# A change to a kernel

A Trainium2 kernel in raw Bass. Each change is traced through the code before it is run; then its result is given, and at the end why.

## The inputs

From the reference program:

~~~python
D_MODEL = 1024
BATCH = 1
SEQ = 256
DEPTH = 2
N_META = 16
Q_BLOCK = 128
ROPE_THETA = 500000.0
RMS_EPS = 1e-6
MLA_HEADS = 8
MLA_NOPE = 64
MLA_ROPE = 32
MLA_V = 64
MLA_Q_RANK = 384
MLA_KV_RANK = 256
DIFF_HEADS = 4
DIFF_DH = 64
DIFF_ROPE = DIFF_DH // 4
D_FF = -(-(8 * D_MODEL) // (3 * 256)) * 256
COL_Q_LAT = MLA_Q_RANK
COL_KV_LAT = MLA_KV_RANK
COL_K_ROPE = MLA_ROPE
COL_DIFF_Q = DIFF_HEADS * 2 * DIFF_DH
COL_DIFF_K = DIFF_HEADS * 2 * DIFF_DH
COL_DIFF_V = DIFF_HEADS * 2 * DIFF_DH
COL_GATE_A = D_MODEL
COL_GATE_B = D_MODEL
IN_COLS = COL_Q_LAT + COL_KV_LAT + COL_K_ROPE + COL_DIFF_Q + COL_DIFF_K + COL_DIFF_V + COL_GATE_A + COL_GATE_B
kernel_name = "hybrid_mla_diffattn_gated_block"
_drawn_inputs = setup_inputs
def setup_inputs(seed: int = 0) -> dict:
    key = jax.random.key(seed)
    ks = jax.random.split(key, 20)
    f32 = jnp.float32
    def w(k, shape, fan_in):
        return jax.random.normal(k, shape, f32) * (fan_in ** -0.5)
    def gain(k, shape):
        return 1.0 + 0.02 * jax.random.normal(k, shape, f32)
    return {
        "x": jax.random.normal(ks[0], (BATCH, SEQ, D_MODEL), f32),
        "meta_tokens": jax.random.normal(ks[1], (N_META, D_MODEL), f32),
        "norm_mix_pre": gain(ks[2], (DEPTH, D_MODEL)),
        "norm_mix_post": gain(ks[3], (DEPTH, D_MODEL)),
        "norm_ffn_pre": gain(ks[4], (DEPTH, D_MODEL)),
        "norm_ffn_post": gain(ks[5], (DEPTH, D_MODEL)),
        "w_in": w(ks[6], (DEPTH, D_MODEL, IN_COLS), D_MODEL),
        "mla_q_norm": gain(ks[7], (DEPTH, MLA_Q_RANK)),
        "mla_kv_norm": gain(ks[8], (DEPTH, MLA_KV_RANK)),
        "mla_w_uq": w(ks[9], (DEPTH, MLA_Q_RANK, MLA_HEADS * (MLA_NOPE + MLA_ROPE)), MLA_Q_RANK),
        "mla_w_ukv": w(ks[10], (DEPTH, MLA_KV_RANK, MLA_HEADS * (MLA_NOPE + MLA_V)), MLA_KV_RANK),
        "w_o_mla": w(ks[11], (DEPTH, MLA_HEADS * MLA_V, D_MODEL), MLA_HEADS * MLA_V),
        "diff_lambda": 0.1 * jax.random.normal(ks[12], (DEPTH, 4, DIFF_DH), f32),
        "diff_subln": gain(ks[13], (DEPTH, 2 * DIFF_DH)),
        "w_o_diff": w(ks[14], (DEPTH, DIFF_HEADS * 2 * DIFF_DH, D_MODEL), DIFF_HEADS * 2 * DIFF_DH),
        "w_out": w(ks[15], (DEPTH, D_MODEL, D_MODEL), D_MODEL),
        "w_gate_up": w(ks[16], (DEPTH, D_MODEL, 2 * D_FF), D_MODEL),
        "w_down": w(ks[17], (DEPTH, D_FF, D_MODEL), D_FF),
    }
def setup_inputs(seed=0):
    import zlib
    import numpy as np
    out = dict(_drawn_inputs(seed))
    spreads = {}
    factors = {'norm_ffn_post': 3.379,
     'mla_q_norm': 8.0,
     'mla_kv_norm': 7.302,
     'diff_lambda': 8.0,
     'diff_subln': 7.788}
    for name, (base, spread) in spreads.items():
        noise = np.random.default_rng([zlib.crc32(name.encode()), seed]).standard_normal(out[name].shape)
        drawn = base * np.exp(spread * noise) if base else spread * noise
        out[name] = __import__('jax').numpy.asarray(drawn.astype(out[name].dtype))
    for name, factor in factors.items():
        out[name] = (out[name] * factor).astype(out[name].dtype)
    return out
~~~

## The kernel

This version passes the check below. Parts that the changes do not touch are left out, as marked.

~~~python
import concourse.bass as bass
from concourse import mybir
from contextlib import ExitStack
import math
import numpy as np
P = 128
D_MODEL, SEQ, DEPTH, N_META = 1024, 256, 2, 16
TOK = SEQ + N_META
MLA_HEADS, NOPE, ROPE, MLA_V = 8, 64, 32, 64
Q_RANK, KV_RANK = 384, 256
DIFF_HEADS, DIFF_DH = 4, 64
DIFF_ROPE = DIFF_DH // 4
# ... lines 13 to 19 left out
QC, KVC = Q_RANK // P, KV_RANK // P
# ... lines 21 to 26 left out
RING, RAW, AHEAD, BANKS = 8, 4, 6, 4
EXTRA = 2
HI_AHEAD = AHEAD + 1
CH = [(0, 16), (16, 144), (144, 272)]
KEYS = [(0, 128), (128, 256), (256, 272)]
B0, B1, A0, A1 = 0, 272, 272, 416
HEAD_SUMS = 448
E_COLS = A0 + 2 * P
T_A0, T_B0, T_A1, T_B1, T_B2 = 0, 128, 256, 272, 400
PT_COLS = 416
UNITS = DIFF_HEADS + MLA_HEADS
MAPS = 2 * DIFF_HEADS + MLA_HEADS
PRODUCTS = DIFF_HEADS + MLA_HEADS // 2
# ... lines 40 to 48 stand in the diff
    return u + 1 if u < DIFF_HEADS else DIFF_HEADS + (u - DIFF_HEADS) // 2 + 1
def ends_product(u):
    return u < DIFF_HEADS or (u - DIFF_HEADS) % 2 == 1
def token_chunks(t0):
    return [c for c in CH if c[0] >= t0]
NORMS = 7
PRE_MIX, NQ, NKV, NDIFF, POST_MIX, PRE_FFN, POST_FFN = range(NORMS)
# ... lines 56 to 58 left out
ENDS = {"lat": [1] * 6, "dq": [1] * 4, "dk": [1] * 4, "dv": [1] * 4, "uq": [2, 2, 2], "ukv": [4, 4],
        "gate": [1] * 16, "oa": [2] * 4, "ob": [2] * 4, "out": [1] * 8, "gu": [1] * (2 * FC),
# ... lines 61 to 78 left out
class Plan:
    def __init__(self):
# ... lines 81 to 83 left out
        for l in range(DEPTH):
            order = [(n, i) for n in ("lat", "dq", "dk") for i in range(len(ends_of(l, n)))] + TURNS
            order += [(n, i) for n in ("gate", "oa", "ob", "out", "gu", "down") for i in range(len(ends_of(l, n)))]
# ... lines 87 to 102 left out
        self.bank, self.before = [], []
# ... lines 104 to 129 left out
def build_trunk(nc: bass.Bass, xT, x_rows, first_weights, weights, lam_in, consts, gain_rows, out):
# ... lines 131 to 134 left out
    with ctx:
        base = -(-nc.sbuf_base // 32) * 32
        def place(at, tensors):
            made = []
            for name, shape, dt in tensors:
                size = int(np.prod(shape[1:])) * (2 if dt == bf16 else 4)
                made.append(nc.alloc_sbuf_tensor_at(name, shape, dt, offset=at))
                at += -(-size // 32) * 32
            return made, at
        (w_raw, w_hi, w_lo, x_sb, hh, hl, y, rstd_h, rstd_q, acc, sq, rc_d, rs_d, rc_q, rs_q,
         cst, identb, maskb, small, pm_room, tres), at = place(base, [
# ... lines 146 to 155 left out
        (e_second,), _ = place(base + 4 * ((RAW + 2 * RING) * SLOT + GAIN_COLS + 4 * KC * TOK + 2 * TOK), [("e_second", [P, 2, A1], f32)])
# ... lines 157 to 159 left out
        lat_tmp_at = at - 4 * 3 * TOK
# ... lines 161 to 163 left out
        att0 = at
        (q_t, dqk, v_tok, gates), at = place(att0, [
            ("q_t", [P, MLA_HEADS, TOK], f32), ("dqk_t", [P, 8, TOK], f32),
            ("v_tok", [P, 3, 1024], f32), ("gates", [P, 16, TOK], f32)])
        gates_last_at = at - 4 * TOK
        k_t = nc.alloc_sbuf_tensor_at("k_t", [P, MLA_HEADS, TOK], f32, offset=base + 4 * ((RAW + 2 * RING) * SLOT + GAIN_COLS + 3 * KC * TOK))
        lat_at = at
        (lat_hi, lat_lo), at = place(lat_at, [("lat_hi", [P, QC + KVC, TOK], f32r), ("lat_lo", [P, QC + KVC, TOK], f32r)])
        (e_t, pt, ptm), _ = place(lat_at, [("e_t", [P, 2, E_COLS], f32), ("pt", [P, 2, N_META + PT_COLS], f32), ("ptm", [P, UNITS, 16], f32)])
        assert _ <= at
        v_at = at
        (kv_t, dv_t), at = place(v_at, [("kv_t", [P, MLA_HEADS, TOK], f32), ("dv_t", [P, DIFF_HEADS, TOK], f32)])
        (am_hi, am_lo, od), _ = place(v_at, [("am_hi", [P, 4, TOK], f32r), ("am_lo", [P, 4, TOK], f32r),
                                             ("od", [P, DIFF_HEADS, TOK], f32)])
        assert _ <= at
        (b_t,), at = place(at, [("b_t", [P, 4, TOK], f32)])
        (pt_a,), _ = place(base + 4 * ((RAW + 2 * RING) * SLOT + GAIN_COLS + 4 * KC * TOK + 6 * TOK), [("pt_a", [P, 2, N_META + PT_COLS], f32)])
        (pt_b0,), _ = place(lat_at + 4 * (2 * E_COLS + 2 * (N_META + PT_COLS) + 16 * UNITS), [("pt_b0", [P, N_META + PT_COLS], f32)])
        assert _ <= lat_at + 4 * 10 * TOK
        (pt_b1,), _ = place(lat_tmp_at + 4 * TOK, [("pt_b1", [P, N_META + PT_COLS], f32)])
        moved = nc.dram_tensor("moved", (DEPTH * len(MOVED) * A1, P), f32).ap()
# ... lines 185 to 229 left out
        def sem(name):
            return ctx.enter_context(nc.semaphore(name))
        piece_in = [sem(f"piece_in{q}") for q in range(len(PIECES))]
        rows_in, row_squared = sem("rows_in"), sem("row_squared")
        piece_hi, piece_lo = sem("piece_hi"), sem("piece_lo")
        raw_in = [sem(f"raw_in{i}") for i in range(RAW)]
        x_in = [sem(f"x_in{q}") for q in range(5)]
        id_in, tables_in, mask_in, lam_loaded, out_done = (sem(n) for n in ("id_in", "tables_in", "mask_in", "lam_loaded", "out_done"))
        hi_ready, lo_ready = sem("hi_ready"), sem("lo_ready")
        pe_done, tile_free, act_free = sem("pe_done"), sem("tile_free"), sem("act_free")
        dve_step = sem("dve_step")
        warm_ready, const_ready, lam_ready, lam_exp = sem("warm_ready"), sem("const_ready"), sem("lam_ready"), sem("lam_exp")
        sq_ready, sq_added = sem("sq_ready"), sem("sq_added")
        norm_sum, norm_std, norm_rec, norm_bc, norm_ready = (sem(n) for n in ("norm_sum", "norm_std", "norm_rec", "norm_bc", "norm_ready"))
        r_ready, h_hi, h_lo = sem("r_ready"), sem("h_hi_ready"), sem("h_lo_ready")
        lat_ready_hi = sem("lat_hi_ready")
        rope_in, rope_done, kr_ready, kr_copied = sem("rope_in"), sem("rope_done"), sem("kr_ready"), sem("kr_copied")
        k_copied, q_placed = sem("k_copied"), sem("q_placed")
        v_ready, v_copied = sem("v_ready"), sem("v_copied")
        v_padded, probs_padded = sem("v_padded"), sem("probs_padded")
# ... lines 250 to 256 stand in the diff
        od_summed = sem("od_summed")
        od_squared, od_ready, od_hi_ready, od_lo_ready = sem("od_squared"), sem("od_ready"), sem("od_hi_ready"), sem("od_lo_ready")
        sig_ready, mix_ready, mix_hi, mix_lo = sem("sig_ready"), sem("mix_ready"), sem("mix_hi"), sem("mix_lo")
        gain_rows_in, r_turned, r_tok_ready = sem("gain_rows_in"), sem("r_turned"), sem("r_tok_ready")
        r_sent = sem("r_sent")
        o_done, o_summed, o_biased, o_rooted, o_scaled, o_inverse, o_ready = (
            sem(n) for n in ("o_done", "o_summed", "o_biased", "o_rooted", "o_scaled", "o_inverse", "o_ready"))
        silu_done, ff_prod, ff_hi_ready, ff_lo_ready = sem("silu_done"), sem("ff_prod"), sem("ff_hi_ready"), sem("ff_lo_ready")
# ... lines 265 to 277 left out
        def maps_of(u):
            if u < DIFF_HEADS:
                return [(4, e_t[:, u % 2, :], 0), (5, e_second[:, u % 2, :], 2)]
            return [(4 + u % 2, e_t[:, u % 2, :], 0)]
        def probs_of(u):
            if u not in MOVED:
                return pt[:, u % 2, :]
            return pt_a[:, u % 2, :] if (u - MOVED[0]) // 2 % 2 == 0 else (pt_b0, pt_b1)[u % 2][:, :]
        def moved_rows(l, u):
            return moved[(moved_to(l, u) - 1) * A1:moved_to(l, u) * A1, :]
        def T0(l):
            return 0 if l < DEPTH - 1 else N_META
        def boundary_from(b):
            return N_META if b >= 2 * DEPTH - 1 else 0
        @block.sync
        def _(sp):
            def load(n, width, i=None, per=0):
                m = n if i is None else n + per * i
                if n >= FIRST + RAW:
                    sp.wait_ge(lo_ready, m - RAW + 1)
                src = weights[bass.ds(m * P, P), 0:width] if i is not None else weights[m * P:(m + 1) * P, 0:width]
                sp.dma_start(w_raw[:, n % RAW, 0:width], src).then_inc(raw_in[n % RAW], 16)
            for i, (a, b) in enumerate(PIECES):
                if a in (0, 1, 2, 4, 6):
                    q = X_OF[a]
                    xs = slice(GAIN_COLS + a * TOK if a else 0, GAIN_COLS + X_PARTS[q][1] * TOK)
                    sp.dma_start(x_sb[:, xs], xT[:, xs]).then_inc(x_in[q], 16)
                if i >= 2:
                    ws = slice(FIRST * P * a, FIRST * P * b)
                    sp.dma_start(w_first[:, ws], first_weights[:, ws]).then_inc(piece_in[i], 16)
# ... lines 308 to 310 left out
            sp.dma_start(x_tok[:, 1:3, :], x_rows[:, D_MODEL:].rearrange("p (c d) -> p c d", c=2)).then_inc(rows_in, 16)
            sp.dma_start(x_tok[0:N_META, 0, :], x_rows[0:N_META, 0:D_MODEL]).then_inc(rows_in, 16)
            load(7, SLOT)
            sp.dma_start(cst[:, 0:P], consts[:, 0:P]).then_inc(id_in, 16)
            sp.dma_start(cst[:, P:], consts[:, 512:C_ALL]).then_inc(tables_in, 16)
            sp.dma_start(stage, consts[:, P:512 + P].rearrange("p (a b) -> p a b", a=2)[:, :, 0:256]).then_inc(mask_in, 16)
            sp.dma_start(lam_raw, lam_in).then_inc(lam_loaded, 16)
            first = FIRST + RAW
            for l in range(DEPTH):
                d0 = plan.slot[l, "down", 0]
                end = d0 if l < DEPTH - 1 else plan.slots
                def send_probs(u):
# ... lines 323 to 340 stand in the diff
                    for j in range(RING):
                        load(first + j, SLOT, i, RING)
                for n in range(first + whole * RING, at):
                    load(n, SLOT)
# ... lines 345 to 351 stand in the diff
                    for j in range(RING):
                        load(first + j, SLOT, i, RING)
                for n in range(first + whole * RING, end):
                    load(n, SLOT)
                if l < DEPTH - 1:
                    with sp.Fori(0, KC // 2) as i:
                        for j in range(RING):
                            load(d0 + j, DOWN_SPLIT[j % 4] * P, i, RING)
                    first = d0 + 4 * KC
            sp.wait_ge(pe_done, plan.tile_done[plan.tile[DEPTH - 1, "out", KC - 1]])
            sp.dma_start(gain_bc[:, :], gain_rows).then_inc(gain_rows_in, 16)
            for c in range(2):
                for n in range(2):
                    cols = slice(n * HALF, (n + 1) * HALF)
                    sp.wait_ge(o_ready, 2 * c + n + 1)
                    sp.dma_start(out[c * P:(c + 1) * P, cols], o_tok[:, c, cols]).then_inc(out_done, 16)
            sp.wait_ge(out_done, 16 * 4)
        @block.scalar
        def _(act):
            def split(n, i=None, per=0):
                if n >= plan.slots:
                    return
                u, v = (0, 0) if i is None else (per * i, 4 * per * i)
                act.wait_ge(raw_in[n % RAW], 16 * (n // RAW) + v)
                if n >= RING:
                    act.wait_ge(pe_done, plan.slot_done[n - RING] + u)
                if i is None and n in key_rotary_slots:
                    raw, pair = key_rotary_weights(n)
                    act.activation(pair[:, :, 0:ROPE], raw, ACT.Copy).then_inc(hi_ready, 1)
                    return
                act.activation(w_hi[:, n % RING, :], w_raw[:, n % RAW, :], ACT.Copy).then_inc(hi_ready, 1)
# ... lines 383 to 401 left out
            def latent_eps(K):
                act.wait_ge(norm_std, K + 1)
                act.activation(eps_h, std[K % 2][:, 0:len(CH)], ACT.Square, scale=math.sqrt(EPS)).then_inc(eps_ready, 1)
            def latent(l, i):
                c0 = T0(l) if i < QC else 0
                t, K = plan.tile[l, "lat", i], NORMS * l + (NQ if i < QC else NKV)
# ... lines 408 to 414 stand in the diff
            def root(K, bank, width, t0, heads=1, col=0):
                act.wait_ge(norm_sum, K)
                if K >= 2:
                    act.wait_ge(norm_rec, K - 1)
                n = heads * len(token_chunks(t0))
                act.activation(std[K % 2][:, 0:n], ps[bank][:, col:col + n], ACT.Sqrt, bias=eps, scale=1.0 / width).then_inc(norm_std, 1)
# ... lines 421 to 469 left out
            for l in range(DEPTH):
# ... lines 471 to 473 left out
                for i in range(6):
                    if l or i:
                        split(S("lat") + i + HI_AHEAD)
# ... lines 477 to 484 left out
                for i in range(4):
                    split(S("dq") + i + HI_AHEAD)
# ... lines 487 to 490 left out
                for n in range(S("dq") + 4, S("dk") + 4):
                    split(n + HI_AHEAD)
                for st, i in TURNS:
                    split(S(st, i) + HI_AHEAD)
# ... lines 495 to 514 left out
                def exps(u):
                    if u - 2 in MOVED:
                        act.wait_ge(probs_turned, moved_to(l, u - 2))
                    for m, (bank, e, s) in enumerate(maps_of(u)):
                        act.wait_ge(negmax_ready, MAPS * l + first_map(u) + m + 1)
                        for part, (a, b) in enumerate(((B0, B1), (A0, A1))):
                            scale = DIFF_SCALE if u < DIFF_HEADS else pscale[:, part:part + 1]
                            last = act.activation(e[:, a:b], ps[bank][:, a:b], ACT.Exp, bias=mx[u % 2][:, s + part:s + part + 1],
                                                  scale=scale, accum_out=sm[u % 2][:, s + part:s + part + 1])
                        last.then_inc(exp_ready, 1)
                def hi_out(u):
                    if not ends_product(u):
                        return
                    act.wait_ge(pv_ready, PRODUCTS * l + products_to(u))
                    if u < DIFF_HEADS:
# ... lines 530 to 535 stand in the diff
                    act.wait_ge(pt_ready, turned_to(l, u))
                    b = u % 2
                    act.activation(pt[:, b, N_META:], ps[6][:, 0:PT_COLS], ACT.Copy).then_inc(pt_copied, 1)
                for i in range(16):
                    u = i - 4
                    if u < 0:
                        split(S("gate") + i + HI_AHEAD)
# ... lines 543 to 551 left out
                        elif l == 0:
                            act.wait_ge(meta_shift, 1)
                            act.activation(pm[:, 1, 0:128], pm[:, 0, 0:128], ACT.Exp, scale=pscale[0:16, 2:3])
                            act.activation(pm[:, 1, 128:256], pm[:, 0, 128:256], ACT.Exp, scale=DIFF_SCALE).then_inc(meta_exp, 1)
                        continue
                    exps(u)
                    if u >= 1:
# ... lines 559 to 567 stand in the diff
                        act.activation(ptm[0:16, :, :], ps[7][0:16, 256:256 + 16 * UNITS].rearrange("p (a b) -> p a b", a=UNITS), ACT.Copy).then_inc(meta_copied, 1)
                    if u == UNITS - 1:
                        act.activation(idle_act, eps, ACT.Sqrt)
                    if u == 5:
                        act.wait_ge(out_copied, PRODUCTS * l + DIFF_HEADS)
                        w = TOK - t0
                        act.activation(od_sq[:, 0:DIFF_HEADS * w].rearrange("p (a b) -> p a b", a=DIFF_HEADS), od[:, :, t0:], ACT.Square).then_inc(od_squared, 1)
                hi_out(MOVED[-1])
                pt_evac(UNITS - 1)
# ... lines 577 to 593 stand in the diff
                    if m < KC - 1:
                        emptied(act, t)
                        square(K, m, y[:, m, t0:], t0)
                    else:
                        act.wait_ge(pe_done, plan.tile_done[t])
                        square(K, m, ps[bank_of(t)][:, t0:TOK], t0)
                def mix_split(m):
                    act.wait_ge(mix_ready, KC * l + m + 1)
                    act.activation(hh[:, m, t0:], gates[:, 8 + m, t0:], ACT.Copy).then_inc(mix_hi, 1)
                split(S("ob") + HI_AHEAD)
                for i in range(4):
                    if i < 3:
                        split(S("ob") + i + 1 + HI_AHEAD)
                    mix_split(2 * i)
                    mix_split(2 * i + 1)
                for m in range(KC):
                    split(S("out") + m + HI_AHEAD)
# ... lines 611 to 614 left out
                def pair(j, i=None, first=False):
# ... lines 616 to 620 left out
                    split(s + HI_AHEAD, i, per)
# ... lines 622 to 627 left out
                    split(s + 1 + HI_AHEAD, i, per)
# ... lines 629 to 641 left out
                if l < DEPTH - 1:
                    for m in range(KC):
                        for j in range(4):
                            split(SD + 4 * m + j + HI_AHEAD)
# ... lines 646 to 650 left out
            for k in range(FC):
                split(SD + k + HI_AHEAD)
# ... lines 653 to 655 left out
                elif 6 <= k < 14:
                    b = k - 6
                    act.wait_ge(r_sent, 16 * 4)
                    rows = r_tok[32 * (b % 4):32 * (b % 4) + 32, b // 4, :].rearrange("p (m j) -> p m j", j=32)
                    act.dma_start(rows, tokens[b]).then_inc(r_tok_ready, 16)
# ... lines 661 to 670 left out
        def _(pool):
# ... lines 672 to 692 left out
            for l in range(DEPTH):
# ... lines 694 to 715 left out
                for p in (probs_of(MOVED[0]), probs_of(MOVED[1]), pt_b0, pt_b1):
                    ins = pool.memset(p[:, N_META + T_A1:].rearrange("p (c q) -> p c q", q=16)[:, ::(T_B2 - T_A1) // 16, :], 0.0)
                ins.then_inc(edges_padded, 1)
                if l == 0:
                    for u in range(UNITS):
                        if u - (2 if u not in MOVED else 4) in (0, 1, 4, 5):
                            pool.wait_ge(pv_ready, products_to(u - (2 if u not in MOVED else 4)))
                        if u >= UNITS - 2:
                            pool.wait_ge(pv_ready, DIFF_HEADS)
                        pool.tensor_copy(probs_of(u)[:, 0:N_META], ptm[:, u, :]).then_inc(meta_placed, 1)
# ... lines 726 to 729 left out
                for m in range(KC):
                    emptied(pool, plan.tile[l, "ob", m])
# ... lines 732 to 752 left out
        def _(dve):
# ... lines 754 to 760 left out
            def split(n, i=None, per=0):
                if n >= plan.slots:
                    return
                u = 0 if i is None else per * i
                dve.wait_ge(hi_ready, n + 1 + u)
                if i is None and n in key_rotary_slots:
                    raw, pair = key_rotary_weights(n)
                    dve.tensor_tensor(pair[:, :, ROPE:], raw, pair[:, :, 0:ROPE].bitcast(f32), ALU.subtract).then_inc(lo_ready, 1)
                    return
                dve.tensor_tensor(w_lo[:, n % RING, :], w_raw[:, n % RAW, :], w_hi[:, n % RING, :].bitcast(f32),
                                  ALU.subtract).then_inc(lo_ready, 1)
# ... lines 772 to 780 left out
            def evac(t, dst, factor, rows=slice(0, P), t0=0):
                dve.wait_ge(pe_done, plan.tile_done[t])
                dve.tensor_tensor(dst, ps[bank_of(t)][rows, t0:TOK], factor, ALU.mult).then_inc(tile_free, 1)
# ... lines 784 to 871 left out
            for l in range(DEPTH):
# ... lines 873 to 881 left out
                if l:
                    for i in range(5):
                        split(S("lat") + i + AHEAD)
# ... lines 885 to 892 left out
                split(S("lat") + (5 if l else 3) + AHEAD)
# ... lines 894 to 912 left out
                for st, base_c in (("dq", 0), ("dk", 4)):
# ... lines 914 to 917 left out
                    for i in range(4):
                        if l or st == "dk":
                            split(S(st) + i + AHEAD)
# ... lines 921 to 938 left out
                for st, i in TURNS:
                    if st != "ukv":
                        split(S(st, i) + AHEAD)
# ... lines 942 to 947 left out
                    elif st == "ukv":
                        for h in range(4 * i, 4 * i + 4):
                            evac(TL("ukv", h), kv_t[:, h, :], rstd_kv[:, :])
                            if h == 4 * i:
                                split(S(st, i) + AHEAD)
                    elif i == 0:
# ... lines 954 to 960 left out
                def negmax(u):
                    U = UNITS * l + u
                    if U >= 2:
                        dve.wait_ge(probs_ready, U - 1)
                    for m, (bank, _, s) in enumerate(maps_of(u)):
                        dve.wait_ge(scores_ready, MAPS * l + first_map(u) + m + 1)
                        dve.reduce_max(mx[u % 2][:, s:s + 1], ps[bank][:, B0:B1], AX.X)
                        v = step(dve.reduce_max(mx[u % 2][:, s + 1:s + 2], ps[bank][:, A0:A1], AX.X))
# ... lines 969 to 973 left out
                def probs(u):
# ... lines 975 to 979 left out
                    after(v)
                    v = step(dve.tensor_scalar(e[:, B0:B1], e[:, B0:B1], s[:, 0:1], None, ALU.mult))
                    ins = dve.tensor_scalar(e[:, A0:A1], e[:, A0:A1], s[:, 1:2], None, ALU.mult)
                    if u >= DIFF_HEADS:
                        ins.then_inc(probs_ready, 1)
                        if u in MOVED:
# ... lines 986 to 992 stand in the diff
                    dve.wait_ge(exp_ready, M + 2)
                    v = step(dve.reciprocal(s[:, 2:4], s[:, 2:4]))
                    after(v)
                    v = step(dve.tensor_scalar(s[:, 2:4], s[:, 2:4], neglam[:, l:l + 1], None, ALU.mult))
                    after(v)
                    for part, (a, b), done in ((1, (A0, A1), probs_first), (0, (B0, B1), probs_ready)):
                        dve.scalar_tensor_tensor(out=e[:, a:b], in0=e_second[:, u % 2, a:b], scalar=s[:, 2 + part:3 + part],
                                                 in1=e[:, a:b], op0=ALU.mult, op1=ALU.add).then_inc(done, 1)
                def out_part(u):
                    if u >= DIFF_HEADS and ends_product(u):
                        k = (u - DIFF_HEADS) // 2
                        dve.wait_ge(out_hi, MLA_HEADS // 2 * l + k + 1)
                        dve.tensor_tensor(am_lo[:, k, t0:], ps[7][:, t0:TOK], am_hi[:, k, t0:].bitcast(f32),
                                          ALU.subtract).then_inc(out_copied, 1)
                for i in range(16):
                    u = i - 4
                    if u < 0:
                        split(S("gate") + i + AHEAD)
# ... lines 1011 to 1029 left out
                            after(v)
                            dve.tensor_tensor(pm[:, 2, 128:192], pm[:, 2, 128:192], pm[:, 2, 192:256], ALU.add).then_inc(meta_probs, 1)
                        if i == 3:
                            negmax(0)
                        gate(i)
                        continue
                    if u:
# ... lines 1037 to 1049 stand in the diff
                dve.reciprocal(head_rec[:, 0:n], head_std[:, 0:n]).then_inc(norm_rec, 1)
                dve.wait_ge(norm_rec, K + 1)
# ... lines 1052 to 1057 stand in the diff
                    evac(TL("oa") + m, gates[:, m, t0:], gates[:, m, t0:], t0=t0)
                    if m in (4, 5):
                        for d in (2 * m - 8, 2 * m - 7):
# ... lines 1061 to 1068 stand in the diff
                    dve.tensor_tensor(hl[:, m, t0:], gates[:, 8 + m, t0:], hh[:, m, t0:].bitcast(f32), ALU.subtract).then_inc(mix_lo, 1)
# ... lines 1070 to 1077 stand in the diff
                mix_low(KC - 2)
                mix_low(KC - 1)
                def to_y(K, t, m):
                    if m < KC - 1:
                        dve.wait_ge(pe_done, plan.tile_done[t])
                    else:
                        dve.wait_ge(sq_ready, plan.sq0[K] + m + 1)
                    dve.tensor_copy(y[:, m, t0:], ps[bank_of(t)][:, t0:TOK]).then_inc(tile_free, 1)
                for m in range(KC):
                    split(S("out") + m + AHEAD)
# ... lines 1088 to 1091 left out
                split(S("gu") + AHEAD)
# ... lines 1093 to 1095 left out
                def pair(j, i=None, first=False):
# ... lines 1097 to 1100 left out
                    if not first:
                        split(s + AHEAD, i, RING)
                    for k, buf in ((0, gbuf), (1, ubuf)):
# ... lines 1104 to 1107 left out
                        if k == 0:
                            split(s + 1 + AHEAD, i, RING)
                    if not first:
                        lo_ff(j - 1, i)
                    if l == DEPTH - 1 and i is None and j >= 2:
                        for c in (2 * j - 4, 2 * j - 3):
                            dve.transpose(turned[:, c::KC, :], r[:, c, N_META:].rearrange("p (b i) -> p b i", i=32)).then_inc(r_turned, 1)
# ... lines 1115 to 1128 left out
                if l < DEPTH - 1:
                    for m in range(KC):
                        for j in range(4):
                            split(S("down") + 4 * m + j + AHEAD)
# ... lines 1133 to 1136 left out
            for k in range(FC):
                split(S("down") + k + AHEAD)
# ... lines 1139 to 1155 left out
        def _(pe):
            def slot_ready(n, i=None):
                pe.wait_ge(lo_ready, n + 1 + (0 if i is None else RING * i))
            def bank_free(t, i=None, per=0):
                if i is not None:
                    emptied(pe, t - BANKS, per * i)
                elif plan.before[t] is not None:
                    emptied(pe, plan.before[t])
            def block(t, n, at, width, hi, lo, t0, first, last, ahead=0):
                dst = ps[bank_of(t + ahead)][0:width, t0:TOK]
                wh, wl = (w[:, n % RING, at:at + width] for w in (w_hi, w_lo))
# ... lines 1167 to 1169 left out
            def tile(t, n, at, width, src, t0, i=None, per=0, inside=None):
                bank_free(t, i, per)
                for k, (a, b) in enumerate(src):
                    if inside and k in inside:
                        inside[k]()
                    mm = block(t, n, at + k * width, width, a, b, t0, k == 0, k == len(src) - 1, ahead=0 if i is None else per)
# ... lines 1176 to 1220 left out
            def key_rotary_tile(t, n, src):
                bank_free(t)
                pe.matmul(ps[bank_of(t)][0:2 * ROPE, 0:TOK], w_hi[:, n % RING, 0:2 * ROPE], src[0][0], start=True, stop=False)
                for k, (x_hi, x_lo) in enumerate(src):
                    at = 2 * ROPE * k
                    pe.matmul(ps[bank_of(t)][0:ROPE, 0:TOK], w_hi[:, n % RING, at:at + ROPE], x_lo, start=False, stop=False)
                    if k:
                        mm = pe.matmul(ps[bank_of(t)][0:2 * ROPE, 0:TOK], w_hi[:, n % RING, at:at + 2 * ROPE], x_hi, start=False, stop=k == KC - 1)
# ... lines 1229 to 1271 left out
            for l in range(DEPTH):
# ... lines 1273 to 1304 left out
                for st, i in TURNS:
# ... lines 1306 to 1309 left out
                    elif st == "uq":
# ... lines 1311 to 1351 left out
                def meta_transposes():
                    pe.wait_ge(meta_probs, 1)
                    for u in range(UNITS):
# ... lines 1355 to 1358 left out
                def scores(u):
                    U = UNITS * l + u
# ... lines 1361 to 1363 left out
                    for bank, (q_b, k) in zip(banks, qk(u, 144, 272)):
                        pe.matmul(bank[:, B0:B1], q_b, k, start=True, stop=False)
                    for bank, (q_a, k) in zip(banks, qk(u, 16, 144)):
                        pe.matmul(bank[:, A0:A1], q_a, k[:, 0:144], start=False, stop=False)
# ... lines 1368 to 1377 left out
                def transposes(u):
                    if u < DIFF_HEADS:
                        pe.wait_ge(probs_first, DIFF_HEADS * l + u + 1)
                    else:
                        pe.wait_ge(probs_ready, UNITS * l + u + 1)
                    if u == 0:
                        pe.wait_ge(probs_padded, l + 1)
                    else:
                        pe.wait_ge(pt_copied, turned_to(l, u) - 1)
                    e = maps_of(u)[0][1]
                    for end, src in ((T_A1 + 16, A0 + P), (T_A0 + P, A0), (T_B2 + 16, B0 + 2 * P), (T_B0 + P, B0), (T_B1 + P, B0 + P)):
                        if u < DIFF_HEADS and end == T_B2 + 16:
                            pe.wait_ge(probs_ready, UNITS * l + u + 1)
                        mm = pe.transpose(ps[6][:, end - P:end], e[:, src:src + P], ident)
# ... lines 1392 to 1398 stand in the diff
                        pe.wait_ge(out_copied, PRODUCTS * l + products_to(u) - 1)
                    if l == 0:
                        pe.wait_ge(meta_placed, u + 1)
                    if u < DIFF_HEADS:
                        parts = [(u, 0, P, P * u)]
                    else:
                        col = P * (DIFF_HEADS + (u - DIFF_HEADS) // 2)
                        parts = [(u - 1, 0, MLA_V, col), (u, MLA_V, P, col + MLA_V)]
                    first_at = 0 if l == 0 else N_META
                    for unit, a, b, col in parts:
                        pe.matmul(ps[7][a:b, first_at:TOK], v_tok[:, 0, col:col + b - a], probs_of(unit)[:, first_at:N_META + T_A1], start=True, stop=False)
                    for unit, a, b, col in parts:
                        pe.matmul(ps[7][a:b, 128:TOK], v_tok[:, 1, col:col + b - a], probs_of(unit)[:, N_META + T_A1:N_META + T_B2], start=False, stop=False)
                    for unit, a, b, col in parts:
                        mm = pe.matmul(ps[7][a:b, 256:TOK], v_tok[:, 2, col:col + b - a], probs_of(unit)[:, N_META + T_B2:], start=False, stop=True)
                    mm.then_inc(pv_ready, 1)
                for i in range(16):
# ... lines 1416 to 1418 left out
                        inside = {4: first_scores}
                    elif u == 0 and l == 0:
                        inside = {2: meta_transposes}
                    slot_ready(S("gate") + i)
                    tile(TL("gate") + i, S("gate") + i, 0, P, late, t0, inside=inside)
                    if u >= 0:
                        if u < UNITS - 1:
# ... lines 1426 to 1433 stand in the diff
                            transposes(u)
                    elif i < 3:
                        v_transposes(i)
                        if i == 2:
                            keys_ready()
                            if l == 0:
                                pe.wait_ge(const_ready, 2)
                                meta_rows()
                def first_output_tiles(src):
                    def chunk(m, k):
                        mm = block(TL("oa") + m, S("oa") + m // 2, (m % 2 * 4 + k) * P, P, *src[k], t0, k == 0, k == 3)
                        if k == 3:
                            mm.then_inc(pe_done, 1)
                    def heads_ready(k):
                        pe.wait_ge(out_copied, PRODUCTS * l + DIFF_HEADS + k + 1)
# ... lines 1449 to 1466 stand in the diff
                    bank_free(TL(st) + 1)
                    for k in range(4):
                        chunk_ready(k)
                        for m in range(2):
                            mm = block(TL(st) + m, S(st), (m * 4 + k) * P, P, *src[k], t0, k == 0, k == 3)
                            if k == 3:
# ... lines 1473 to 1475 left out
                for m in range(3, KC):
                    if m % 2 == 0:
                        slot_ready(S("oa") + m // 2)
                    tile(TL("oa") + m, S("oa") + m // 2, (m % 2) * 4 * P, P, src, t0)
                src = [(od_hi[:, k, t0:], od_lo[:, k, t0:]) for k in range(4)]
                two_half_tiles("ob", src, lambda k: pe.wait_ge(od_lo_ready, DIFF_HEADS * l + k + 1))
                for m in range(2, KC):
                    if m % 2 == 0:
                        slot_ready(S("ob") + m // 2)
                    tile(TL("ob") + m, S("ob") + m // 2, (m % 2) * 4 * P, P, src, t0)
# ... lines 1486 to 1517 left out
            def part(k, c, n):
                at, n0 = N_META + P * c, (d0 + k) % RING
                x_hi, x_lo = ff_hi[:, k, at:at + P], ff_lo[:, k, at:at + P]
# ... lines 1521 to 1546 left out
def rope_table(rot, rows, period):
# ... lines 1548 to 1552 left out
    for p0 in range(rows, P, period):
# ... lines 1554 to 1567 left out
def pack_weights(w_in, w_uq, w_ukv, w_oa, w_ob, w_out, w_gu, w_down):
# ... lines 1569 to 1573 left out
    def put(n, parts):
        at = 0
        for a in parts:
            packed[n, :, at:at + a.shape[1]] = a
            at += a.shape[1]
    for l in range(DEPTH):
        S = lambda name, i=0: plan.slot[l, name, i]
# ... lines 1581 to 1590 left out
        for h in range(MLA_HEADS):
            at = (h % 4) * KVC * P
            packed[S("ukv", h // 4), :, at:at + KVC * P] = blocks(w_ukv[l], 0, KVC, h * P, P)
        for i in range(16):
            put(S("gate") + i, [blocks(w_in[l], 0, KC, O_G + i * P, P)])
        for i in range(4):
            put(S("oa") + i, [blocks(w_oa[l], 0, 4, (2 * i + q) * P, P) for q in range(2)])
            put(S("ob") + i, [blocks(w_ob[l], 0, 4, (2 * i + q) * P, P) for q in range(2)])
# ... lines 1599 to 1642 left out
~~~

## The check

Each version is built for the chip and then run in the instruction-level simulator with its race detector on. The run must end, and the outputs must be finite and agree with the reference within bounds. A version can fail by a data race, a semaphore race, a deadlock, NaN or inf, wrong values, a read of memory that it has not written, or a refusal by the build. The simulator fills memory that was never written with NaN and refuses most reads of bytes that still belong to an earlier tile.

## Change 1, to the kernel above

~~~diff
--- before.py
+++ after.py
@@ -40,9 +40,12 @@
 def first_map(u):
     return 2 * u if u < DIFF_HEADS else u + DIFF_HEADS
 MOVED = range(DIFF_HEADS, UNITS - 2)
-MOVES = 4
+SENDS = 4
+FETCHES = 2
 def moved_to(l, u):
     return len(MOVED) * l + u - MOVED[0] + 1
+def pair_moved_to(l, u):
+    return len(MOVED) // 2 * l + (u - MOVED[0]) // 2 + 1
 def turned_to(l, u):
     return (UNITS - len(MOVED)) * l + (u if u < MOVED[0] else u - len(MOVED)) + 1
 def products_to(u):
@@ -250,7 +253,8 @@
         meta_half, meta_scores, meta_shift, meta_exp = (sem(n) for n in ("meta_half", "meta_scores", "meta_shift", "meta_exp"))
         meta_probs, meta_pt, meta_copied, meta_placed = sem("meta_probs"), sem("meta_pt"), sem("meta_copied"), sem("meta_placed")
         probs_first = sem("probs_first")
-        probs_turned, probs_sent, probs_landed, edges_padded = sem("probs_turned"), sem("probs_sent"), sem("probs_landed"), sem("edges_padded")
+        probs_turned, probs_landed, edges_landed, edges_padded = (sem(n) for n in ("probs_turned", "probs_landed", "edges_landed", "edges_padded"))
+        probs_sent = [sem(f"probs_sent{i}") for i in range(2)]
         scores_ready, negmax_ready, exp_ready, probs_ready = (sem(n) for n in ("scores_ready", "negmax_ready", "exp_ready", "probs_ready"))
         pt_ready, pt_copied, pv_ready, out_hi, out_copied = (sem(n) for n in ("pt_ready", "pt_copied", "pv_ready", "out_hi", "out_copied"))
         eps_ready = sem("eps_ready")
@@ -323,18 +327,18 @@
                     sp.wait_ge(probs_turned, moved_to(l, u))
                     to = moved_rows(l, u).rearrange("(b k) q -> k b q", k=32)
                     for g in range(4):
-                        sp.dma_start(to[:, :, 32 * g:32 * g + 32], e_second[32 * g:32 * g + 32, u % 2, :].rearrange("p (b q) -> p b q", q=32)).then_inc(probs_sent, 16)
+                        sp.dma_start(to[:, :, 32 * g:32 * g + 32], e_second[32 * g:32 * g + 32, u % 2, :].rearrange("p (b q) -> p b q", q=32)).then_inc(probs_sent[u % 2], 16)
                 def fetch_probs(u):
                     if u == MOVED[0]:
                         sp.wait_ge(edges_padded, l + 1)
                     if u >= MOVED[0] + 4:
                         sp.wait_ge(pv_ready, PRODUCTS * l + products_to(u - 4))
-                    sp.wait_ge(probs_sent, 16 * MOVES * moved_to(l, u))
+                    if moved_to(l, u) > 1:
+                        sp.wait_ge(probs_landed, 16 * FETCHES * (moved_to(l, u) - 1))
+                    sp.wait_ge(probs_sent[u % 2], 16 * SENDS * pair_moved_to(l, u))
                     p, rows = probs_of(u), moved_rows(l, u)
                     sp.dma_start(p[:, N_META + T_B0:].rearrange("p (c q) -> p c q", c=2)[:, :, 0:P], rows[B0:B0 + 2 * P, :].rearrange("(c k) q -> k c q", c=2)).then_inc(probs_landed, 16)
                     sp.dma_start(p[:, N_META + T_A0:N_META + T_A0 + P], rows[A0:A0 + P, :]).then_inc(probs_landed, 16)
-                    for at, row in ((T_A1, A0 + P), (T_B2, B0 + 2 * P)):
-                        sp.dma_start(p[0:16, N_META + at:N_META + at + 16], rows[row:row + 16, P - 16:]).then_inc(probs_landed, 16)
                 at = plan.slot[l, "gate", 14] + MOVED[0]
                 whole = (at - first) // RING
                 with sp.Fori(0, whole) as i:
@@ -345,7 +349,9 @@
                 for u in MOVED:
                     load(at + u - MOVED[0], SLOT)
                     send_probs(u)
-                    fetch_probs(u)
+                    if u > MOVED[0]:
+                        fetch_probs(u - 1)
+                fetch_probs(MOVED[-1])
                 first = at + len(MOVED)
                 whole = (end - first) // RING
                 with sp.Fori(0, whole) as i:
@@ -408,7 +414,7 @@
                 act.wait_ge(pe_done, plan.tile_done[t])
                 if l and i == 0:
                     act.wait_ge(pt_ready, turned_to(0, UNITS - 1))
-                    act.wait_ge(probs_landed, 16 * MOVES * moved_to(0, MOVED[-1]))
+                    act.wait_ge(probs_landed, 16 * FETCHES * moved_to(0, MOVED[-1]))
                 square(K, i if i < QC else i - QC, ps[bank_of(t)][:, c0:TOK], c0)
                 act.activation(lat_hi[:, i, c0:], ps[bank_of(t)][:, c0:TOK], ACT.Copy,
                                scale=gain[:, l, G_Q + i:G_Q + i + 1]).then_inc(lat_ready_hi, 1)
@@ -530,6 +536,16 @@
                         act.activation(od[:, u, t0:], ps[7][:, t0:TOK], ACT.Copy).then_inc(out_copied, 1)
                         return
                     act.activation(am_hi[:, (u - DIFF_HEADS) // 2, t0:], ps[7][:, t0:TOK], ACT.Copy).then_inc(out_hi, 1)
+                def fetch_edges(u):
+                    if u == MOVED[0]:
+                        act.wait_ge(edges_padded, l + 1)
+                    if u >= MOVED[0] + 4:
+                        act.wait_ge(pv_ready, PRODUCTS * l + products_to(u - 4))
+                    if moved_to(l, u) > 1:
+                        act.wait_ge(edges_landed, 16 * 2 * (moved_to(l, u) - 1))
+                    act.wait_ge(probs_sent[u % 2], 16 * SENDS * pair_moved_to(l, u))
+                    for at, row in ((T_A1, A0 + P), (T_B2, B0 + 2 * P)):
+                        act.dma_start(probs_of(u)[0:16, N_META + at:N_META + at + 16], moved_rows(l, u)[row:row + 16, P - 16:]).then_inc(edges_landed, 16)
                 def pt_evac(u):
                     if u in MOVED:
                         return
@@ -559,9 +575,11 @@
                         pt_evac(u - 1)
                     if 2 <= u < DIFF_HEADS + 2:
                         hi_out(u - 2)
-                    elif u - 3 in MOVED:
-                        hi_out(u - 3)
+                    elif u - 4 in MOVED:
+                        hi_out(u - 4)
                     split(S("gate") + i + HI_AHEAD)
+                    if u - 2 in MOVED:
+                        fetch_edges(u - 2)
                     if u == 0 and l == 0:
                         act.wait_ge(meta_pt, 1)
                         act.wait_ge(probs_padded, 1)
@@ -577,17 +595,24 @@
                 act.wait_ge(norm_sum, K0 + NDIFF)
                 n = head_blocks(l)
                 act.activation(head_std[:, 0:n], ps[6][:, HEAD_SUMS:HEAD_SUMS + n], ACT.Sqrt, bias=eps, scale=1.0 / (2 * DIFF_DH)).then_inc(norm_std, 1)
+                split(S("oa") + HI_AHEAD)
                 hi_out(UNITS - 1)
-                for q in range(4):
+                def sigmoids(q):
                     emptied(act, TL("gate") + 4 * q + 3)
                     act.activation(gates[:, 4 * q:4 * q + 4, t0:], gates[:, 4 * q:4 * q + 4, t0:], ACT.Sigmoid).then_inc(sig_ready, 1)
-                    if q % 2:
-                        split(S("oa") + q // 2 + HI_AHEAD)
-                for i in range(2, 4):
-                    split(S("oa") + i + HI_AHEAD)
-                    for d in range(2 * i - 4, 2 * i - 2):
+                def heads_hi(a, b):
+                    for d in range(a, b):
                         act.wait_ge(od_ready, DIFF_HEADS * l + d + 1)
                         act.activation(od_hi[:, d, t0:], od[:, d, t0:], ACT.Copy, scale=gsub[:, l:l + 1]).then_inc(od_hi_ready, 1)
+                sigmoids(0)
+                split(S("oa") + 1 + HI_AHEAD)
+                sigmoids(1)
+                heads_hi(0, 2)
+                split(S("oa") + 2 + HI_AHEAD)
+                heads_hi(2, 4)
+                sigmoids(2)
+                split(S("oa") + 3 + HI_AHEAD)
+                sigmoids(3)
                 def square_tile(K, t, m):
                     if m == KC - 2:
                         act.activation(idle_act, eps, ACT.Sqrt)
@@ -986,7 +1011,7 @@
                             after(v)
                             dve.wait_ge(probs_ready, UNITS * l + u + 1)
                             if u - 2 in MOVED:
-                                dve.wait_ge(probs_sent, 16 * MOVES * moved_to(l, u - 2))
+                                dve.wait_ge(probs_sent[u % 2], 16 * SENDS * pair_moved_to(l, u - 2))
                             dve.transpose(e_second[:, u % 2, :], e[:, 0:A1]).then_inc(probs_turned, 1)
                         return
                     step(ins)
@@ -1037,13 +1062,14 @@
                         negmax(u)
                     split(S("gate") + i + AHEAD)
                     probs(u)
-                    if u - 3 in MOVED:
-                        out_part(u - 3)
+                    if u - 4 in MOVED:
+                        out_part(u - 4)
                     gate(i)
                     if u == 6:
                         n = head_blocks(l)
                         dve.wait_ge(od_squared, l + 1)
                         dve.tensor_reduce(head_part[:, 0:n], od_sq[:, 0:32 * n].rearrange("p (b j) -> p b j", j=32), AX.X, ALU.add, apply_transpose=True).then_inc(od_summed, 1)
+                split(S("oa") + AHEAD)
                 K = K0 + NDIFF
                 n = head_blocks(l)
                 dve.wait_ge(norm_std, K + 1)
@@ -1052,6 +1078,7 @@
                 dve.transpose(head_rstd[:, 0:32 * n].rearrange("p (b j) -> p b j", j=32), head_rec[:, 0:n, None].to_broadcast([P, n, 32])).then_inc(norm_bc, 1)
                 out_part(MOVED[-1])
                 out_part(UNITS - 1)
+                split(S("oa") + 1 + AHEAD)
                 for m in range(KC):
                     if m % 4 == 0:
                         dve.wait_ge(sig_ready, 4 * l + m // 4 + 1)
@@ -1061,8 +1088,8 @@
                             dve.wait_ge(od_hi_ready, DIFF_HEADS * l + d + 1)
                             dve.scalar_tensor_tensor(out=od_lo[:, d, t0:], in0=od[:, d, t0:], scalar=gsub[:, l:l + 1],
                                                      in1=od_hi[:, d, t0:].bitcast(f32), op0=ALU.mult, op1=ALU.subtract).then_inc(od_lo_ready, 1)
-                    if m % 2:
-                        split(S("oa") + m // 2 + AHEAD)
+                    if m in (2, 5, 7):
+                        split(S("oa") + {2: 2, 5: 3, 7: 4}[m] + AHEAD)
                 dve.memset(idle, 0.0).then_inc(norm_ready, 1)
                 def mix_low(m):
                     dve.wait_ge(mix_hi, KC * l + m + 1)
@@ -1070,8 +1097,8 @@
                 for m in range(KC):
                     if m % 4 == 0:
                         dve.wait_ge(sig_ready, 4 * l + m // 4 + 3)
-                    if m % 2 == 0:
-                        split(S("ob") + m // 2 + AHEAD)
+                    if m in (0, 2, 4):
+                        split(S("ob") + m // 2 + 1 + AHEAD)
                     evac(TL("ob") + m, gates[:, 8 + m, t0:], gates[:, 8 + m, t0:], t0=t0)
                     if m >= 2:
                         mix_low(m - 2)
@@ -1392,7 +1419,8 @@
                     mm.then_inc(pt_ready, 1)
                 def pv(u):
                     if u in MOVED:
-                        pe.wait_ge(probs_landed, 16 * MOVES * moved_to(l, u))
+                        pe.wait_ge(probs_landed, 16 * FETCHES * moved_to(l, u))
+                        pe.wait_ge(edges_landed, 16 * 2 * moved_to(l, u))
                     else:
                         pe.wait_ge(pt_copied, turned_to(l, u))
                     if l or u:
@@ -1426,8 +1454,8 @@
                             scores(u + 1)
                         if 0 < u <= DIFF_HEADS:
                             pv(u - 1)
-                        elif u - 2 in MOVED and ends_product(u - 2):
-                            pv(u - 2)
+                        elif u - 3 in MOVED and ends_product(u - 3):
+                            pv(u - 3)
                         if u == UNITS - 2:
                             head_sums()
                         if u not in MOVED:
@@ -1449,18 +1477,20 @@
                     slot_ready(S("oa"))
                     bank_free(TL("oa"))
                     bank_free(TL("oa") + 1)
-                    for k in range(3):
+                    for k in range(2):
                         heads_ready(k)
                         for m in range(2):
                             chunk(m, k)
-                    pv(UNITS - 1)
+                    pv(MOVED[-1])
                     slot_ready(S("oa") + 1)
                     bank_free(TL("oa") + 2)
-                    for k in range(3):
+                    for k in range(2):
                         chunk(2, k)
-                    heads_ready(3)
-                    for m in range(3):
-                        chunk(m, 3)
+                    pv(UNITS - 1)
+                    for k in range(2, 4):
+                        heads_ready(k)
+                        for m in range(3):
+                            chunk(m, k)
                 def two_half_tiles(st, src, chunk_ready):
                     slot_ready(S(st))
                     bank_free(TL(st))
~~~

### Trace

1. The hunks in order.
   - Constants: `SENDS = 4`, `FETCHES = 2`, `pair_moved_to`. MOVED is 4..9, UNITS 12, PRODUCTS 8.
   - Semaphores: `probs_sent` becomes two by parity; `edges_landed` is added.
   - SP: sends signal `probs_sent[u % 2]`; the fetch drops its two edge copies and waits on `probs_landed`; `fetch_probs` runs one unit behind.
   - ACT latent: wait count uses FETCHES.
   - ACT: new `fetch_edges`, called at u-2; `hi_out` goes from u-3 to u-4.
   - ACT tail: one split before `hi_out(UNITS - 1)`; sigmoids and od_hi reordered.
   - DVE: parity wait before the transpose into e_second; `out_part` u-4; splits moved.
   - PE: `pv` waits on both landing counts; pv at u-3; `pv(9)` moves into the first output tiles.

2. Send counts. `pair_moved_to(0, u)` is 1,1,2,2,3,3 for u=4..9, and starts at 4 in layer 1. Unit 4 brings `probs_sent[0]` to 64, unit 6 to 128, unit 8 to 192. Can unit 6's sends add to the count before 64 is complete? Send 6 waits `probs_turned` 3, and DVE turns unit 6 only after `probs_sent[0]` reaches 64. So 64 means exactly unit 4's four copies, for SP, ACT and DVE alike.

3. Landing counts. Fetch 4 adds 32 to `probs_landed`; fetch 5 first waits 32, fetch 6 waits 64, fetch 9 waits 160. Layer 1's fetch 4 waits 192. The edge copies follow the same pattern through `edges_landed`, 32 per unit. PE's wait at pv(5) is 64 on each, and nothing of unit 6 is issued before 64. The Trainium skill, on DMA, warns that copies in flight sharing a semaphore can fill each other's count; here only copies of one unit share it and every wait asks for their full sum.

4. Bytes written by the split fetch. `p[:, N_META + T_B0:]` has 416-128 = 288 columns, two runs of 144, of which 128 are written: 128..256 and 272..400. The A0 copy writes 0..128. The edges write 256..272 and 400..416 on partitions 0..15, the columns Pool zeroes (chunks 0 and 9). The two queues never touch the same bytes. ACT waits `edges_padded` at unit 4 itself, so it does not borrow SP's wait. Zeros for partitions 16 and up come from the memset, so no unwritten read arises.

5. Buffer reuse. Units 8 and 9 reuse pt_a. Both fetchers wait `pv_ready` for `products_to(4) = 5`, which is pv(5), the reader of units 4 and 5. Is layer 1's memset of pt_a behind the later pv(9)? Pool in layer 0 waits for the ob tiles, which PE issues after pv(9). For pt_b0 under lat_hi, ACT has waited `edges_landed` 96 inside `fetch_edges(7)`, covering unit 6, and `probs_landed` 192; its `pt_ready` wait follows transposes(11), issued after pv(7). The reuse closes.

6. PE order. u=8 runs pv(5), u=10 runs pv(7); pv(9) and pv(11) fall in the output tiles. Each pair is covered once. ACT: hi_out(5) at u=9, hi_out(7) at u=11, then hi_out(9) and hi_out(11). DVE: out_part(5) at 9, out_part(7) at 11, then 9 and 11. Bank 7 is guarded by `out_copied`: pv(7) waits 5, pv(9) waits 6, pv(11) waits 7. The skill's PSUM page makes simultaneous access by two engines an error; these waits separate them.

7. Can the loop hang? ACT at u=6 waits send 4, which needs DVE probs(4). At u=10 `fetch_edges(8)` waits pv(5), which PE runs at u=8 after scores(9); pv(5) needs edges of 5 (ACT u=7) and fetch 5 (SP after send 6, from DVE u=6). Send 8 lies behind fetch 6, which needs no pv. `hi_out(5)` at ACT u=9 precedes `fetch_edges(7)`; pv(5) does not need those edges. At u=11, hi_out(7) needs PE's pv(7), which needs edges 7 from ACT u=9 and fetch 7, behind send 8. All dependencies point backward.

8. SP loads. `at` = gate+18. `load(at + u - 4)` needs `lo_ready` for slot gate+10+u, split by DVE at iteration u before probs(u). ACT at u=11 splits gate+22, loaded before send 8. ACT's gate+23 was loaded before send 9. Slot gate+24 comes after fetch 9, which needs pv(5), unit 9's own sends and earlier landings only. No loop through pv(9).

9. Slot order after the loop. ACT: 22, then 23, 24, 25, 26 for oa, then ob at 27, 28, 29, 30 and out at 31. DVE: 21, then 22, 23, 24, 25, 26 at m=7, then 27, 28, 29 and out at 30. None skipped or repeated, so `hi_ready` and `lo_ready` counts hold.

10. Tail cycles. ACT split 23 waits gate tile 15, issued by PE before any late pv. hi_out(9) waits pv(9), which follows oa chunks 0 and 1; those need out_part(7), already done at DVE u=11. pv(11) waits `pt_evac(11)`, after hi_out(9) on ACT. DVE's norm work waits ACT's root, which follows both. Split 24 waits oa tile 1, hence heads_ready(3), hence hi_out(11): earlier on ACT, and out_part(11) precedes DVE split 23.

11. Does od_hi wait on something later? od_ready's producer is on left-out lines, but the printed DVE norm_bc transpose precedes the oa loop, and that whole loop is printed without an od_ready increment. Split 25 needs oa tile 3, with gate 15's bank. Split 26 needs tiles 4 and 5, whose banks free after DVE evacuates oa 0 and 1 under sig 1. DVE m=5 needs od_hi 2 and 3, issued after split 25. DVE ob m=4 needs ACT split 29, behind mix_split(1), which needs ob 0 and 1 only. No cycle.

12. Accumulation. oa tiles 0, 1 and 2 sit in three different banks and pv in bank 7, so opening them in turn does not clear another group's written bits. k runs 0,1 then 2,3 for each m with start at k=0; `pe_done` rises for m=0,1,2 in order.

13. The riskiest new access is ACT's edge copy into pt_a for units 8 and 9, closed by `act.wait_ge(pv_ready, PRODUCTS * l + products_to(u - 4))` with PE's `edges_landed` wait. No fault was found; the remaining doubt lies in unprinted aliases of the buffers that are now read later. The forecast is a pass.

Verdict before the run: it passes the check (chance of passing: 84 in 100).

### Result

The version passed the check. It also gave the right result on a Trainium2 chip.

## Why change 1 passed

A near version failed with a semaphore race:

~~~text
SemaphoreRace: SP (I-243) waits for semaphore $165 probs_sent >= 64, which can be met by SP (I-230) (incremented it to 16), SP (I-231) (incremented it to 32), SP (I-232) (incremented it to 48), SP (I-233) (incremented it to 64) and also by SP (I-237) (incremented it to 80), SP (I-238) (incremented it to 96), SP (I-239) (incremented it to 112), SP (I-240) (incremented it to 128): on hardware the wait may pass after either.
~~~

From that version to this one (the hunks that bear on the fault; 2 others are left out):

~~~diff
--- before.py
+++ after.py
@@ -252,6 +254,6 @@
         meta_probs, meta_pt, meta_copied, meta_placed = sem("meta_probs"), sem("meta_pt"), sem("meta_copied"), sem("meta_placed")
         probs_first = sem("probs_first")
-        (probs_turned, probs_sent, probs_landed, edges_landed, edges_padded) = (
-            sem(n) for n in ("probs_turned", "probs_sent", "probs_landed", "edges_landed", "edges_padded"))
+        probs_turned, probs_landed, edges_landed, edges_padded = (sem(n) for n in ("probs_turned", "probs_landed", "edges_landed", "edges_padded"))
+        probs_sent = [sem(f"probs_sent{i}") for i in range(2)]
         scores_ready, negmax_ready, exp_ready, probs_ready = (sem(n) for n in ("scores_ready", "negmax_ready", "exp_ready", "probs_ready"))
         pt_ready, pt_copied, pv_ready, out_hi, out_copied = (sem(n) for n in ("pt_ready", "pt_copied", "pv_ready", "out_hi", "out_copied"))
@@ -326,5 +328,5 @@
                     to = moved_rows(l, u).rearrange("(b k) q -> k b q", k=32)
                     for g in range(4):
-                        sp.dma_start(to[:, :, 32 * g:32 * g + 32], e_second[32 * g:32 * g + 32, u % 2, :].rearrange("p (b q) -> p b q", q=32)).then_inc(probs_sent, 16)
+                        sp.dma_start(to[:, :, 32 * g:32 * g + 32], e_second[32 * g:32 * g + 32, u % 2, :].rearrange("p (b q) -> p b q", q=32)).then_inc(probs_sent[u % 2], 16)
                 def fetch_probs(u):
                     if u == MOVED[0]:
@@ -334,5 +336,5 @@
                     if moved_to(l, u) > 1:
                         sp.wait_ge(probs_landed, 16 * FETCHES * (moved_to(l, u) - 1))
-                    sp.wait_ge(probs_sent, 16 * SENDS * moved_to(l, u))
+                    sp.wait_ge(probs_sent[u % 2], 16 * SENDS * pair_moved_to(l, u))
                     p, rows = probs_of(u), moved_rows(l, u)
                     sp.dma_start(p[:, N_META + T_B0:].rearrange("p (c q) -> p c q", c=2)[:, :, 0:P], rows[B0:B0 + 2 * P, :].rearrange("(c k) q -> k c q", c=2)).then_inc(probs_landed, 16)
@@ -542,5 +544,5 @@
                     if moved_to(l, u) > 1:
                         act.wait_ge(edges_landed, 16 * 2 * (moved_to(l, u) - 1))
-                    act.wait_ge(probs_sent, 16 * SENDS * moved_to(l, u))
+                    act.wait_ge(probs_sent[u % 2], 16 * SENDS * pair_moved_to(l, u))
                     for at, row in ((T_A1, A0 + P), (T_B2, B0 + 2 * P)):
                         act.dma_start(probs_of(u)[0:16, N_META + at:N_META + at + 16], moved_rows(l, u)[row:row + 16, P - 16:]).then_inc(edges_landed, 16)
~~~

The place most easily broken is the count of the sends. `fetch_probs(u - 1)` now runs after `send_probs(u)`, so two units' sends are in flight when the first is awaited. In the near version both added to one `probs_sent`. The message shows it: SP's wait for 64 can be met by I-230 to I-233, likely unit 4's four copies, and also by I-237 to I-240, likely unit 5's, which take the count to 128. The Trainium skill on DMA states the rule: with two DMAs in flight on one semaphore, a wait can pass before the first has fully landed.

Here `.then_inc(probs_sent[u % 2], 16)` puts units 4 and 5 on different semaphores, and the waits use `16 * SENDS * pair_moved_to(l, u)`: 64 for both. The next user of the same parity, unit 6, cannot add early: its send waits `probs_turned` 3, and DVE transposes unit 6 only after `dve.wait_ge(probs_sent[u % 2], 16 * SENDS * pair_moved_to(l, u - 2))`, which is 64. In layer 1, unit 4's send has behind it SP's earlier fetch of unit 8, which waited 192. The kernel before the change could share one semaphore because each fetch waited for its own send before the next send was issued.

The trace in hindsight. The forecast was right. Step 2 decided it: it asked whether unit 6 could fill unit 4's 64 and closed that with DVE's wait before the transpose. It did not name the layer boundary, which SP's own wait at 192 closes.

False: step 5 says "pt_b0 under lat_hi". `lat_hi` takes (QC + KVC) * TOK = 5 * 272 = 1360 floats from `lat_at`, and `pt_b0` starts 2 * 528 + 2 * 432 + 16 * 12 = 2112 floats in, so it lies under `lat_lo`, whose writer is on left-out lines. The step's counts hold: `edges_landed` 96 inside `fetch_edges(7)` is units 4 to 6, 16 * 2 * 3 = 96.

Steps 5 and 11 rested partly on left-out lines (Pool's tile use, the producer of `od_ready`). The pass settles the doubt about aliases for the check, and the correct chip run agrees.

To carry over. When a change lets a second DMA batch be issued before the first batch's wait, check that the two batches count on different semaphores, unless the second is ordered after the first's increments or every wait asks for their full sum, and that the next batch on each semaphore is held behind that semaphore's earlier full count.
